# A change to a kernel

A Trainium2 kernel in raw Bass. Each change is traced through the code before it is run; then its result is given, and at the end why.

## The inputs

From the reference program:

~~~python
D_MODEL = 2048
BATCH = 1
SEQ = 256
DEPTH = 2
DEC_BATCH = 8
DEC_SEQ = 4
PAST_LEN = 2048
PAGE_SIZE = 128
N_MIXERS = 2
N_HG = (DEPTH + 1) // 2
N_GLA = DEPTH // 2
HG_KEY = 128
HG_HEADS = D_MODEL // HG_KEY
HG_VAL = D_MODEL // HG_HEADS
HG_DIM = HG_HEADS * HG_KEY
GLA_HEADS = 4
GLA_KEY_DIM = D_MODEL // 2
GLA_VAL_DIM = D_MODEL
GLA_KEY = GLA_KEY_DIM // GLA_HEADS
GLA_VAL = GLA_VAL_DIM // GLA_HEADS
GLA_RANK = 16
GLA_GATE_NORM = 16.0
GLA_IN = 2 * GLA_KEY_DIM + 2 * GLA_VAL_DIM + GLA_RANK
D_FF = 4 * D_MODEL
CHUNK = 64
ALPHA = (2.0 * DEPTH) ** 0.25
BETA = (8.0 * DEPTH) ** -0.25
EPS = 1e-5
kernel_name = "hgrn2_gla_adaln_deepnorm_step"
_drawn_inputs = setup_inputs
def setup_inputs(seed: int = 0) -> dict:
    key = jax.random.key(seed)
    ks = jax.random.split(key, 32)
    nrm = lambda k, shape, s: jax.random.normal(k, shape, jnp.float32) * s
    d_sc = D_MODEL ** -0.5
    hg_w_in = jnp.concatenate([
        nrm(ks[0], (N_HG, D_MODEL, HG_DIM), d_sc),
        nrm(ks[1], (N_HG, D_MODEL, HG_DIM), d_sc),
        nrm(ks[2], (N_HG, D_MODEL, HG_DIM), d_sc * BETA),
        nrm(ks[3], (N_HG, D_MODEL, HG_DIM), d_sc)], -1)
    gla_w_in = jnp.concatenate([
        nrm(ks[4], (N_GLA, D_MODEL, GLA_KEY_DIM), d_sc),
        nrm(ks[5], (N_GLA, D_MODEL, GLA_KEY_DIM), d_sc),
        nrm(ks[6], (N_GLA, D_MODEL, GLA_VAL_DIM), d_sc * BETA),
        nrm(ks[7], (N_GLA, D_MODEL, GLA_VAL_DIM), d_sc),
        nrm(ks[8], (N_GLA, D_MODEL, GLA_RANK), d_sc)], -1)
    return {
        "x_prompt": nrm(ks[9], (BATCH, SEQ, D_MODEL), 1.0),
        "x_sample": nrm(ks[10], (DEC_BATCH, DEC_SEQ, D_MODEL), 1.0),
        "state_hgrn": nrm(ks[11], (N_HG, DEC_BATCH, HG_HEADS, HG_KEY, HG_VAL), 0.5),
        "state_gla": nrm(ks[12], (N_GLA, DEC_BATCH, GLA_HEADS, GLA_KEY, GLA_VAL), 0.5),
        "c_prompt": nrm(ks[13], (BATCH, D_MODEL), 1.0),
        "c_sample": nrm(ks[14], (DEC_BATCH, D_MODEL), 1.0),
        "w_ada": nrm(ks[15], (DEPTH, D_MODEL, 6 * D_MODEL), d_sc * 0.5),
        "b_ada": nrm(ks[16], (DEPTH, 6 * D_MODEL), 0.02),
        "ln_w": 1.0 + nrm(ks[17], (DEPTH, 2, D_MODEL), 0.02),
        "ln_b": nrm(ks[18], (DEPTH, 2, D_MODEL), 0.02),
        "hg_w_in": hg_w_in,
        "hg_lb_raw": nrm(ks[19], (N_HG, HG_DIM), 0.5),
        "hg_norm_w": 1.0 + nrm(ks[20], (N_HG, HG_DIM), 0.02),
        "hg_w_out": nrm(ks[21], (N_HG, HG_DIM, D_MODEL), HG_DIM ** -0.5 * BETA),
        "gla_w_in": gla_w_in,
        "gla_w_gk2": nrm(ks[22], (N_GLA, GLA_RANK, GLA_KEY_DIM), GLA_RANK ** -0.5),
        "gla_b_gk": nrm(ks[23], (N_GLA, GLA_KEY_DIM), 0.1),
        "gla_norm_w": 1.0 + nrm(ks[24], (N_GLA, GLA_VAL_DIM), 0.02),
        "gla_w_out": nrm(ks[25], (N_GLA, GLA_VAL_DIM, D_MODEL), GLA_VAL_DIM ** -0.5 * BETA),
        "w_up": nrm(ks[26], (DEPTH, D_MODEL, D_FF), d_sc),
        "w_down": nrm(ks[27], (DEPTH, D_FF, D_MODEL), D_FF ** -0.5 * BETA),
    }
def setup_inputs(seed=0):
    import zlib
    import numpy as np
    out = dict(_drawn_inputs(seed))
    spreads = {}
    factors = {'hg_norm_w': 8.0, 'gla_norm_w': 8.0}
    for name, (base, spread) in spreads.items():
        noise = np.random.default_rng([zlib.crc32(name.encode()), seed]).standard_normal(out[name].shape)
        drawn = base * np.exp(spread * noise) if base else spread * noise
        out[name] = __import__('jax').numpy.asarray(drawn.astype(out[name].dtype))
    for name, factor in factors.items():
        out[name] = (out[name] * factor).astype(out[name].dtype)
    return out
~~~

## The kernel

This version passes the check below. Parts that the changes do not touch are left out, as marked.

~~~python
import numpy as np
import concourse.bass as bass
from concourse import mybir
F32 = mybir.dt.float32
F32R = mybir.dt.float32r
U8 = mybir.dt.uint8
ALU = mybir.AluOpType
ACT = mybir.ActivationFunctionType
P = 128
D = 2048
KB = D // P
TP, NB, TB = 256, 8, 4
# ... lines 13 to 19 left out
GLA_HEADS, GLA_K, GLA_V, GLA_RANK = 4, 256, 512, 16
# ... lines 21 to 26 left out
AHEAD = 3
ADA_W = 1024
class Stage:
    def __init__(self, before, iters, steps, ada=None, emptied_by="", lead=0, opening=None):
        self.before, self.iters, self.steps, self.lead = before, iters, steps, lead
# ... lines 32 to 35 left out
        order = [("w", g) for g in range(min(AHEAD, steps))]
        a = 0
        for s in range(max(steps, 1)):
# ... lines 39 to 41 left out
            if s + AHEAD < steps:
                order.append(("w", s + AHEAD))
# ... lines 44 to 52 left out
        self.opening = opening or order[:AHEAD] + [("lead", i) for i in range(lead)] + order[AHEAD:]
# ... lines 54 to 68 left out
    def bank_free(self, n, p):
# ... lines 70 to 74 left out
        while p < 0:
            st = st.before
            if st is None or not st.emptied_by:
# ... lines 78 to 92 left out
    def evicted(self, n, at):
        st, at = self, at - RING
        while at < 0:
            if isinstance(n, int) and n == 0:
                st = st.before
                if st is None:
# ... lines 99 to 119 left out
HG = Stage(None, HG_PAIRS, 16, {3: 3, 4: 3, 5: 3, 6: 3, 7: 4}, "AVAV", lead=4 * KB, opening=HG_OPENING)
HGO = Stage(HG, 1, 32, {0: 4, 1: 6, 2: 10, 3: 8, 4: 4}, emptied_by="V" * 8)
MLP0 = Stage(HGO, 4, 64, {s: 4 for s in range(0, 48, 6)}, "A" * 8 + "V" * 8, lead=KB, opening=MLP_OPENING)
LOW = Stage(MLP0, 1, 4, {0: 8, 1: 2, 2: 3, 3: 3}, emptied_by="A")
GLA = Stage(LOW, GLA_HEADS, 24, emptied_by="AAAAVV")
GLO = Stage(GLA, 1, 32, emptied_by="V" * 8)
# ... lines 126 to 134 left out
class Memory:
# ... lines 136 to 139 left out
    def put(self, name, shape, dtype=F32, at=None):
        size = int(np.prod(shape[1:])) * (1 if dtype == U8 else 4)
        size = (size + 31) // 32 * 32
        start = self.at if at is None else at
        assert start + size <= self.top, (name, start + size - self.top)
        t = self.nc.alloc_sbuf_tensor_at(name, list(shape), dtype, offset=start)
        if at is None:
            self.at = start + size
        return t
    def scratch(self, regions, items):
        out, spots = {}, [list(r) for r in regions]
        sized = [(int(np.prod(i[1][1:])) * (1 if U8 in i else 4), i) for i in items]
        for size, (name, shape, *dtype) in sorted(sized, key=lambda si: -si[0]):
# ... lines 153 to 155 left out
            out[name.split(".")[1]] = self.put(name.replace(".", "_"), shape, dtype[0] if dtype else F32, at=spot[0])
            spot[0] += size
        return out
def build_program(nc, A):
# ... lines 160 to 208 left out
    gl = mem.scratch([(mod_at, mod_at + 6 * KB * NSEQ * 4), (c_t_at, rstd_at),
                      (b_ada_at, b_ada_at + DEPTH * 6 * KB * 4), (half, act1), (act1, end)],
                     [("gl.sp", [P, GLA_V]), ("gl.low", [P, T])] + common("gl") + [
# ... lines 212 to 256 left out
    def mixer(m, loads, stores, own):
        names = ("gate_log gates_ready silu_soft silu_lin silu_exp exp_ready sums_ready "
                 "level_ready level_done level_read kd_exp kd_ready turned turned_read s_turned "
                 "s_turned_read s_split s_masked o_done o_read summed rstd_ready o_ready "
                 "att_set att_spread ps_done ps_read ps_stored ss_done ss_read or_done or_read qz_set sel_set").split() + own.split()
# ... lines 262 to 317 left out
    def _(sp):
# ... lines 319 to 324 left out
        def load(st, n, source):
            for at, (kind, i) in enumerate(st.items(n)):
# ... lines 327 to 336 left out
                elif kind == "lead" and st is HG and i >= 2 * KB:
# ... lines 338 to 375 left out
        run(HG, hg_tile, written_out=2)
        run(HGO, out_tile(hg_out))
        run(MLP0, mlp_tile(0))
        run(LOW, lambda n, kind, i: (ada_tile(1, i, 11 * ADA_W) if kind == "a" else
                                     weights(gla_in, i * 512, gla_in.shape[1] - 256)))
        run(GLA, gla_tile)
# ... lines 382 to 387 left out
    def _(pe):
# ... lines 389 to 517 left out
        def hg_level(n, L, prev):
# ... lines 519 to 539 left out
            for h in range(2):
                if L == 8:
                    last = mm(bank[:, h * P:(h + 1) * P], x[:, h, 0:P], x[:, h, P:TP], start=True, stop=True)
                    continue
# ... lines 544 to 641 left out
        def hg_step(n, s, own, prev):
            pn = n - 1
            if prev:
                if s == 1:
                    hg_level(pn, 7, False)
                elif s == 2:
                    hg_level(pn, 8, False)
                elif s == 3:
                    hg_turn(pn, 0)
                    hg_sample_turn(pn)
                elif s == 4:
                    hg_turn(pn, 1)
                    hg_read_out(pn)
                elif s == 5:
                    hg_out_head(pn, 0)
                elif s == 6:
                    hg_sum(pn, 0)
                    hg_prompt_state(pn)
                elif s == 7:
                    hg_out_head(pn, 1)
                elif s == 8:
                    hg_sum(pn, 1)
                if 8 <= s <= 11:
                    hg_sample_state(pn, s - 8, ADA_HG + n)
            if own:
                if s in HG.ada:
                    first = HG.first_ada(s)
                    if first == 0 and prev:
                        pe.wait_ge(H["level_read"], 9 * n - 1)
                    for i in range(first, first + HG.ada[s]):
                        ada(HG, n, i, i, b5, 0, i == 0)
                if s > 10:
                    hg_level(n, s - 10, prev)
                if s == 12:
                    if prev:
                        pe.wait_ge(H["ss_read"], 4 * n)
                    ada_turn(ADA_HG + n, [b7[:, 0:P], b7[:, P:2 * P]], hg["ada"])
        def hg_iteration(n):
            for s in range(16):
                gemm(HG, n, s, s // 4, s % 4, a_hi, a_lo, between=lambda: hg_step(n, s, True, True))
# ... lines 682 to 758 left out
        def ln1_ada(first, last):
            if first == 0:
                pe.wait_ge(mod_ready, ADA_MLP0 + MLP0.iters - 1)
            for i in range(first, last):
                ada(LOW, 0, i, i, b6, 0, i == 0)
        def mlp(st, event, with_ada):
            for n in range(st.iters):
                for s in range(64):
# ... lines 767 to 772 left out
                    elif n == st.iters - 1 and s == 58:
                        between = lambda: provisional_mean(1 if st is MLP0 else 3)
# ... lines 775 to 802 left out
        def gl_level(n, L, prev):
# ... lines 804 to 806 left out
            if L == 0:
                pe.wait_ge(panel_read["A"], GLA.emptied(n, 1)[1])
# ... lines 809 to 833 left out
        def gl_gate(n, j, prev):
            if j == 0:
                if prev:
                    pe.wait_ge(G["ps_read"], 2 * n)
                else:
                    pe.wait_ge(panel_read["A"], LOW.emptied(0, 0)[1])
# ... lines 840 to 842 left out
            mm(b6[:, 0:T], gl["gk2"][:, j, :], gl["low"][:, :],
               start=True, stop=True).then_inc(G["gk_done"], 1)
        def gl_turn_v(n, t):
            if t == 0:
                pe.wait_ge(panel_read["A"], GLA.emptied(n, 3)[1])
# ... lines 848 to 879 left out
        def gl_read_out(n, q):
            for b in (2 * q, 2 * q + 1):
                pe.wait_ge(G["s0_loaded"][b % 4], 32 * n + 16 * (b // 4 + 1))
            if q == 0:
                pe.wait_ge(G["kd_ready"], n + 1)
                pe.wait_ge(G["s_split"], 2 * n + 2)
            for b in range(2):
                for j in range(2):
                    g = 32 * (2 * b + j)
                    last = mm(b7[g:g + 32, :], gl_qw[:, j, b, 32 * q:32 * q + 32],
                              gl["s0"][:, (2 * q + b) % 4, j, :], start=q == 0, stop=q == 3, skip_group_check=True,
                              tile_position=(0, g))
            if q == 3:
                last.then_inc(G["or_done"], 1)
        def gl_sample(n, b):
            pe.wait_ge(G["s_masked"], 8 * n + b + 1)
            if b == 0:
                pe.wait_ge(G["level_read"], 9 * n + 9)
                pe.wait_ge(G["turned_read"], 3 * n + 3)
            else:
                pe.wait_ge(G["ss_read"], 8 * n + b)
            for j, bank in enumerate((b4, b5)):
                last = mm(bank[:, :], gl["ksm"][:, b % 2, j, :], gl["vs"][:, :], start=True, stop=True)
            last.then_inc(G["ss_done"], 1)
        def gl_sample_out(n):
            pe.wait_ge(G["s_split"], 2 * n + 2)
            pe.wait_ge(G["level_read"], 9 * n + 3)
            for v in range(4):
                mm(b6[:, 32 * v:32 * v + 32], gl["vs"][0:64, v * P:(v + 1) * P].bitcast(F32), gl["atts"][:, :], start=v == 0,
                   stop=False, skip_group_check=True)
            pe.wait_ge(G["or_read"], n + 1)
            pe.wait_ge(G["sel_set"], 1)
            for v in range(4):
                last = mm(b6[:, 32 * v:32 * v + 32], gl_os[:, v * P:(v + 1) * P],
                          gl["sel"][:, :, :, :].rearrange("p q b t -> p (q b t)"), start=False, stop=v == 3,
                          skip_group_check=True)
            last.then_inc(G["oi_done"], 1)
        def gl_out_block(n, v):
            bank = (b7, b6)[v % 2]
            if v == 0:
                pe.wait_ge(G["att_spread"], n + 1)
            if v == 1:
                pe.wait_ge(G["oi_read"], n + 1)
            if v >= 2:
                pe.wait_ge(G["o_read"], 4 * n + v - 1)
            mm(bank[:, 0:TP], gl["vt"][:, 0, v * P:(v + 1) * P], gl["att"][:, 0:2, :].rearrange("p a t -> p (a t)"),
               start=True, stop=False, skip_group_check=True)
            mm(bank[:, P:TP], gl["vt"][:, 1, v * P:(v + 1) * P], gl["att"][:, 2, :], start=False, stop=True,
               skip_group_check=True).then_inc(G["o_done"], 1)
        def gl_sum(n):
            pe.wait_ge(G["squared"], n + 1)
            pe.wait_ge(G["ss_read"], 8 * n + 8)
            for v in range(4):
                last = mm(b5[:, 0:T], ones[:, :], gl["v"][:, v, :], start=v == 0, stop=v == 3)
            last.then_inc(G["summed"], 1)
# ... lines 935 to 942 stand in the diff
                    gl_prompt_state(pn, 1)
                if s == 6:
                    pe.wait_ge(*((G["gk_read"], 2 * n + 2) if own else (G["ps_read"], 2 * pn + 2)))
                    gl_sample_out(pn)
                if 6 <= s <= 9:
                    gl_out_block(pn, s - 6)
                if s == 10:
                    gl_sum(pn)
            if own:
                if s == 2:
                    gl_gate(n, 0, prev)
                elif s == 4:
                    gl_gate(n, 1, prev)
                elif 11 <= s <= 19:
                    gl_level(n, s - 11, prev)
                if s == 17:
                    gl_turn_v(n, 0)
                    gl_turn_v(n, 1)
                elif s == 19:
                    gl_turn_vs(n)
                elif s == 20:
                    gl_turn_k(n)
                elif s == 22:
                    gl_prompt_state(n, 0)
                elif s == 23:
                    gl_read_out(n, 0)
                    gl_sample(n, 0)
        for s in range(4):
            if s:
                first = LOW.first_ada(s)
                ln1_ada(first, first + LOW.ada[s])
                pe.wait_ge(a_ready, a_at(3, s))
            gemm(LOW, 0, s, 0, s, a_hi, a_lo, blocks=(1,), between=None if s else first_chunk(3))
        ada_turn(ADA_LOW, [b7[:, 0:P], b7[:, P:2 * P]], ln["ada"])
        def gl_iteration(n, prev):
            for s in range(24):
                gemm(GLA, n, s, s // 4, s % 4, a_hi, a_lo, between=lambda: gl_step(n, s, True, prev))
        gl_iteration(0, False)
        for n in range(1, GLA_HEADS):
            gl_iteration(n, True)
        out_projection(GLO, lambda s: gl_step(GLA_HEADS, s, False, True), 4)
# ... lines 984 to 997 left out
    def _(act):
# ... lines 999 to 1001 left out
        def cast(st, n, g):
            slot, count = st.ring(n, "w", g)
            act.wait_ge(raw_loaded[slot], 16 * count)
            if not isinstance(n, int) or st.tile(n, g) >= SPLIT:
                act.wait_ge(tile_done, st.tile(n, g) - (SPLIT - 1))
            F(w_hi[:, st.split_slot(g)].rearrange("p k n -> p (k n)"), raw[:, slot, :], ACT.Copy).then_inc(hi_ready, 1)
# ... lines 1008 to 1020 left out
        def h_piece(i, e, n):
            first, last_kb = PIECES[n]
            if n >= 3:
                act.wait_ge(a_ready, A_BASE[e] + n - 1)
            act.wait_ge(ln_scaled, 5 * i + n + 1)
            h = ln["h"][:, first // 4 % 2]
            for kb in range(first, last_kb):
                last = F(h[:, kb % 4, 0:TP], z[:, kb, 0:TP], ACT.Identity, scale=c1[:, kb, 0:1], bias=c0[:, kb, 0:1])
            last.then_inc(a_float, 1)
            act.wait_ge(a_float, 4 + 5 * i + n + 1)
            act.wait_ge(a_sample, 4 + 5 * i + n + 1)
            F(a_hi[:, first:last_kb, :], h[:, first % 4:first % 4 + last_kb - first, :], ACT.Copy).then_inc(a_high, 1)
# ... lines 1033 to 1067 left out
        cast(HG, 0, 0)
        act.wait_ge(boot_turned, 13)
        quarter_h(0)
        cast(HG, 0, 1)
        quarter_h(1)
        for g in range(2, 6):
            cast(HG, 0, g)
# ... lines 1075 to 1078 left out
        cast(HG, 0, 6)
        quarter_h(2)
        cast(HG, 0, 7)
        cast(HG, 0, 8)
        quarter_copy(3)
        cast(HG, 0, 9)
        quarter_h(3)
        cast(HG, 0, 10)
        cast(HG, 0, 11)
# ... lines 1088 to 1172 left out
        def hg_step(n, s, own, prev):
# ... lines 1174 to 1200 left out
            if own:
# ... lines 1202 to 1219 left out
        def hg_iteration(n, last_n=False):
            for s in range(16):
                cast(HG, n, s + AHEAD)
                hg_step(n, s, True, True)
# ... lines 1224 to 1230 left out
        def hg_opening():
            cast(HG, 0, 12)
            hg_gate(0, HG_FIRST.index((0, 3)), first_panel(0))
            cast(HG, 0, 13)
# ... lines 1235 to 1238 left out
            cast(HG, 0, 14)
# ... lines 1240 to 1243 left out
            cast(HG, 0, 15)
            for L in range(1, 7):
                level_exp(H, hg, 0, L)
                if L >= 5:
                    cast(HG, 0, 11 + L)
            for h in range(2):
                hg_load(0, h)
            cast(HG, 0, 18)
# ... lines 1252 to 1262 left out
        def out_projection(st, tail):
# ... lines 1264 to 1266 left out
            for s in range(32):
                cast(st, 0, s + AHEAD)
# ... lines 1269 to 1274 left out
        def hg_out_projection():
# ... lines 1276 to 1280 left out
            cast(HGO, 0, 3)
# ... lines 1282 to 1284 left out
            cast(HGO, 0, 4)
            hg_turned(pn, 0)
            hg_sample_turned(pn)
            cast(HGO, 0, 5)
# ... lines 1289 to 1291 left out
            cast(HGO, 0, 6)
            hg_rstd(pn, 0)
            hg_out(pn, 1)
            cast(HGO, 0, 7)
            hg_rstd(pn, 1)
            hg_prompt_state(pn)
            act.wait_ge(H["o_ready"], 2 * HG_PAIRS)
            split_o(3)
            cast(HGO, 0, 8)
            act.wait_ge(ada_used, HGO.ada_tile(0, 2 * KB))
            act.wait_ge(ada_turned, ADA_HGO - 1)
            F(hg["ada"][:, :], b5[:, :], ACT.Copy).then_inc(ada_copied, 1)
            for s in range(6, 32):
                cast(HGO, 0, s + AHEAD)
                if s in (9, 11):
                    hg_store(pn, (s - 9) // 2)
                early_squares(0, s)
        def square(i, n, first, last):
            act.wait_ge(ln_centered, 6 * i + n + 1)
            F(mlp_b["sq"][:, first:last, :], z[:, first:last, :], ACT.Square).then_inc(ln_squared, 1)
        def early_squares(i, s):
            if s == 28:
                mixer_stores(act, i)
                square(i, 0, 0, 4)
            elif s == 30:
                square(i, 1, 4, 8)
            elif s == 31:
                square(i, 2, 8, 12)
                square(i, 3, 12, 14)
        hg_out_projection()
        def filler_copy(used, count, to):
            act.wait_ge(ada_used, used)
            act.wait_ge(ada_turned, count - 1)
            F(to, b6[:, 0:256], ACT.Copy).then_inc(ada_copied, 1)
        def layer_norm(i, e, casts=None):
            square(i, 4, 14, 15)
            square(i, 5, 15, 16)
            act.wait_ge(ln_parts, i + 1)
            F(rstd[:, :], b5[:, 0:T], ACT.Copy, scale=1.0 / 32).then_inc(ln_parts_out, 1)
            act.wait_ge(ln_spread, i + 1)
            step(F(rstd[:, :], rstd[:, :], ACT.Ln, bias=eps[:, :]))
            F(rstd[:, :], rstd[:, :], ACT.Exp, scale=-0.5).then_inc(ln_rstd, 1)
            if e is None:
                return
            h_piece(i, e, 0)
# ... lines 1337 to 1350 stand in the diff
                if not (last_n and st is MLP1 and s + AHEAD >= 64):
                    cast(st, n, s + AHEAD)
                if with_ada and opening and s == 4:
                    filler_copy(MLP0.a0 + KB, ADA_LN0, mlp_b["ada"][:, 0:256])
                if s % 4 == 0 and (8 if opening else 4) <= s <= 32 or opening and s == 7:
                    p = s // 4 - 1
                    panel_done(st, n, s - 1)
                    r = mlp_b["r"][:, p % 2]
                    if p >= 2:
                        act.wait_ge(act_ready, act_base[e] + 8 * n + p - 1)
                    F(r, panel(st, p), ACT.Relu).then_inc(panel_read["A"], 1)
                    act.wait_ge(panel_read["A"], st.emptied(n, p)[1])
                    F(act_hi[:, 2 * p:2 * p + 2, :], r, ACT.Square).then_inc(act_high, 1)
                if with_ada and s == 49:
                    act.wait_ge(ada_used, st.ada_tile(n, st.n_ada))
                    act.wait_ge(ada_turned, ADA_MLP0 - 1 + n)
                    F(mlp_b["ada"][:, :], b4[:, :], ACT.Copy).then_inc(ada_copied, 1)
                if last_n and s >= 32:
                    early_squares(1 if st is MLP0 else 3, s - 32)
        def mlp_stage(st, e, with_ada):
            mlp(st, e, 0, with_ada)
            with act.Fori(1, st.iters - 1) as n:
                mlp(st, e, n, with_ada)
            mlp(st, e, st.iters - 1, with_ada, last_n=True)
        layer_norm(0, 2, MLP0)
        mlp_stage(MLP0, 2, True)
        layer_norm(1, 3, LOW)
        def gl_load(n, b):
            act.dma_start(gl["s0"][:, b % 4], gl_state[cols(n, 1), b].rearrange("h k j v -> (h k) j v")
                          ).then_inc(G["s0_loaded"][b % 4], 16)
        def gl_store(n, b):
            act.wait_ge(G["ss_read"], 8 * n + b + 1)
            act.dma_start(gl_state_out[cols(n, 1), b].rearrange("h k j v -> (h k) j v"), gl["s1"][:, b % 2]
                          ).then_inc(G["s_stored"][b % 2], 16)
        def gl_state_copy(n, j):
            act.wait_ge(G["ps_done"], 2 * n + j + 1)
            F(gl["sp"][:, :], b6[:, :], ACT.Copy).then_inc(G["ps_read"], 1)
            act.wait_ge(G["ps_read"], 2 * n + j + 1)
            act.dma_start(A["new_gla_prompt"][0, 0].rearrange("h (j k) v -> h k j v", j=2)[cols(n, 1), :, j, :]
                          .rearrange("h k v -> (h k) v"), gl["sp"][:, :]).then_inc(G["ps_stored"], 16)
        def gl_step(n, s, own, prev):
            pn = n - 1
            if prev:
                if s == 1:
                    act.wait_ge(G["ps_stored"], 16 * (2 * pn + 1))
                    gl_state_copy(pn, 1)
                if s == 0:
# ... lines 1398 to 1405 stand in the diff
                if s == 6:
                    act.wait_ge(G["oi_done"], pn + 1)
                    F(o_buf[:, cols(4 * pn, 4), TP:T], b6[:, 0:128].rearrange("p (v t) -> p v t", v=4), ACT.Copy
                      ).then_inc(G["oi_read"], 1)
                for v, at in enumerate((6, 7, 8, 9)):
                    if s == at:
                        act.wait_ge(G["o_done"], 4 * pn + v + 1)
                        F(o_buf[:, cols(4 * pn + v, 1), 0:TP].rearrange("p a t -> p (a t)"), (b7, b6)[v % 2][:, 0:TP],
                          ACT.Copy).then_inc(G["o_read"], 1)
                if s == 9:
                    act.wait_ge(G["att_set"], 1)
                    act.wait_ge(G["o_read"], 4 * pn + 4)
                    F(gl["v"][:, :, :], o_buf[:, cols(4 * pn, 4), :], ACT.Square).then_inc(G["squared"], 1)
                if s == 10:
                    head_rstd(G, pn + 1, b5, GLA_V)
            if own:
                if s == 0:
                    if prev:
                        act.wait_ge(G["gk_done"], 2 * n)
                    act.dma_start(gl["gk2"][P - GLA_RANK:P], A["gla_w_gk2"][0].rearrange("r (a c) -> r a c", c=P)
                                  [:, cols(2 * n, 2), :]).then_inc(G["gk2_loaded"], 16)
                if s in (2, 4):
                    j = (s - 2) // 2
                    act.wait_ge(G["gk_done"], 2 * n + j + 1)
                    F(gl["x"][:, 0, j], b6[:, 0:T], ACT.Identity, bias=vec[:, cols(48 + 2 * n + j, 1)]
                      ).then_inc(G["gk_read"], 1)
                if s == 5:
                    act.wait_ge(G["gk_read"], 2 * n + 2)
                    gate_soft(G, gl, n)
                    panel_done(GLA, n, 3)
                    F(gl["q"][:, :, :], panel(GLA, 0), ACT.Copy, scale=GLA_K ** -0.5).then_inc(panel_read["A"], 1)
                elif s == 8:
                    panel_done(GLA, n, 7)
                    F(gl["k"][:, :, :], panel(GLA, 1), ACT.Copy).then_inc(panel_read["A"], 1)
                elif s in (12, 16):
                    j = (s - 12) // 4
                    panel_done(GLA, n, s - 1)
                    F(gl["v"][:, 2 * j:2 * j + 2, :], panel(GLA, 2 + j), ACT.Copy).then_inc(panel_read["A"], 1)
                elif s == 20:
                    panel_done(GLA, n, 19)
                    silu_soft(G, gl["g"][:, 0:2, :], panel(GLA, 4))
                elif s == 21:
                    silu_exp(G, 2 * n + 1, gl["g"][:, 0:2, :])
                if not prev and 8 <= s <= 11:
                    gl_load(0, s - 8)
# ... lines 1451 to 1470 left out
        def gl_iteration(n, prev):
            for s in range(24):
                cast(GLA, n, s + AHEAD)
                gl_step(n, s, True, prev)
            panel_done(GLA, n, 23)
            silu_soft(G, gl["g"][:, 2:4, :], panel(GLA, 5))
        filler_copy(LOW.a0 + KB, ADA_LOW, ln["ada"][:, :])
        panel_done(LOW, 0, 3)
        F(gl["low"][:, :], main[:, LOW.bank(0) + 1, 0:T], ACT.Copy).then_inc(panel_read["A"], 1)
# ... lines 1480 to 1487 left out
        out_projection(GLO, lambda s: gl_step(GLA_HEADS, s, False, True))
# ... lines 1489 to 1504 left out
    def _(dve):
# ... lines 1506 to 1508 left out
        def split(st, n, g):
            slot, _ = st.ring(n, "w", g)
            dve.wait_ge(hi_ready, st.tile(n, g) + 1)
            s = st.split_slot(g)
            V.tensor_tensor(w_lo[:, s].rearrange("p k n -> p (k n)"), raw[:, slot, :],
                            w_hi[:, s].rearrange("p k n -> p (k n)").bitcast(F32), ALU.subtract).then_inc(lo_ready, 1)
# ... lines 1515 to 1598 left out
        split(HG, 0, 0)
        quarter_h(0)
        split(HG, 0, 1)
        quarter_h(1)
        for g in range(2, 6):
            split(HG, 0, g)
        quarter_update(2)
        quarter_terms(2, 3)
        split(HG, 0, 6)
        quarter_h(2)
        split(HG, 0, 7)
        split(HG, 0, 8)
        quarter_update(3)
        quarter_terms(3, 4)
        split(HG, 0, 9)
        quarter_h(3)
        split(HG, 0, 10)
        split(HG, 0, 11)
# ... lines 1617 to 1735 left out
        def hg_scale(pn, h):
            dve.wait_ge(H["rstd_ready"], 2 * pn + h + 1)
            o = o_buf[:, cols(2 * pn + h, 1), :].rearrange("p a t -> p (a t)")
            step(V.tensor_tensor(o, o, rstd[:, :], ALU.mult))
            V.scalar_tensor_tensor(out=o, in0=o, scalar=vec[:, cols(KB + 2 * pn + h, 1)], in1=hg["g"][:, h],
                                   op0=ALU.mult, op1=ALU.mult).then_inc(H["o_ready"], 1)
        def hg_step(n, s, own, prev):
            pn = n - 1
            if prev:
                if s == 1:
                    level_mul(H, hg, pn, 8)
                if s <= 2:
                    hg_read(pn, s + 6, True)
                if s == 2:
                    silu_mul(H, 2 * pn + 2, hg["g"][:, :, :], panel(HG, 3), HG, pn, 3)
                    hg_key_mul(pn)
                if s == 3:
                    hg_spread(pn)
                if s == 4:
                    hg_sample_split(pn)
                if s == 5:
                    hg_masked(pn)
                if 8 <= s <= 11:
                    hg_state(pn, s - 8, (b4, b7, b5, b7)[s - 8])
                if s in (6, 8):
                    hg_scale(pn, (s - 6) // 2)
            if own:
                if s == 5:
                    hg_gate(n)
                elif s == 7:
                    hg_gates(n)
                elif s == 8:
                    silu_lin(H, 2 * n + 1, hg["q"][:, :, :], panel(HG, 1))
                elif s == 9:
                    silu_mul(H, 2 * n + 1, hg["q"][:, :, :], panel(HG, 1), HG, n, 1)
                if s >= 10:
                    level_mul(H, hg, n, s - 9)
                    hg_read(n, s - 10, prev)
                if s == 13:
# ... lines 1775 to 1780 stand in the diff
            if last_n:
                dve.wait_ge(a_high, a_at(1, 0))
                V.tensor_tensor(ol[:, :, :], o_buf[:, 0:4, :], hg["oh"][:, :, :].bitcast(F32), ALU.subtract
                                ).then_inc(a_ready, 1)
            silu_lin(H, 2 * n + 2, hg["g"][:, :, :], panel(HG, 3))
        def hg_opening():
            split(HG, 0, 12)
            hg_gate(0)
            split(HG, 0, 13)
            silu_lin(H, 1, hg["q"][:, :, :], first_panel(1))
            hg_gates(0)
            silu_mul(H, 1, hg["q"][:, :, :], first_panel(1), HG, 0, 1)
            split(HG, 0, 14)
            split(HG, 0, 15)
            dve.wait_ge(masks_set, 1)
            for L in range(1, 7):
                level_mul(H, hg, 0, L)
                hg_read(0, L - 1, False)
                if L >= 5:
                    split(HG, 0, 11 + L)
            split(HG, 0, 18)
            mod_update(0, 2 * KB, 1, ADA_HG, [b7])
            V.memset(hg["qz"][:, :, :, :], 0.0).then_inc(H["qz_set"], 1)
            for h in range(2):
                for b in range(2):
                    g = 32 * (2 * h + b)
                    last = V.tensor_copy(hg["sel"][:, h, :, b, :], ident[:, g:g + 4 * TB].rearrange("p (q t) -> p q t", t=TB))
            last.then_inc(H["sel_set"], 1)
            level_mul(H, hg, 0, 7)
            silu_lin(H, 2, hg["g"][:, :, :], panel(HG, 3))
        hg_opening()
        tally.start("hg_dve")
        with dve.Fori(1, HG_PAIRS - 1) as n:
            tally.at(n, 1)
            hg_iteration(n)
        tally.end(HG_PAIRS - 2)
        hg_iteration(HG_PAIRS - 1, last_n=True)
        def residual(st, n, p, layer, gate, j):
            src = panel(st, p)
# ... lines 1820 to 1855 left out
        def early_norm(i, e, s):
# ... lines 1857 to 1860 left out
            if s == 26 and e is not None:
                layer, which = divmod(i, 2)
                w, b = lnv[:, 0, layer, which, :], lnv[:, 1, layer, which, :]
                nl, shift = (i + 1) // 2, 3 * ((i + 1) % 2)
                sc = mod[:, nl, (shift + 1) * KB:(shift + 2) * KB, :]
                sh = mod[:, nl, shift * KB:(shift + 1) * KB, :]
# ... lines 1867 to 1884 left out
        def out_projection(st, tail, e, layer):
            for c in range(3):
                low_part(e, c, o_buf[:, 4 * c:4 * c + 4, :])
            for s in range(32):
                split(st, 0, s + AHEAD)
# ... lines 1890 to 1902 left out
        def hg_out_projection():
# ... lines 1904 to 1909 left out
            split(HGO, 0, 3)
# ... lines 1911 to 1913 left out
            split(HGO, 0, 4)
            hg_spread(pn)
            hg_sample_split(pn)
            split(HGO, 0, 5)
            split(HGO, 0, 6)
            hg_scale(pn, 0)
            split(HGO, 0, 7)
            hg_scale(pn, 1)
            low_part(1, 3, o_buf[:, 12:16, :])
            split(HGO, 0, 8)
            hg_masked(pn)
            mod_update(1, 0, 2, ADA_HGO, [b7[:, 0:256], b7[:, 256:512]])
            for s in range(6, 32):
                split(HGO, 0, s + AHEAD)
# ... lines 1928 to 1936 left out
        def layer_norm(i, e, splits=None):
            def shift(first, last):
                step(V.tensor_tensor(z[:, first:last, :], z[:, first:last, :],
                                     mu[:, :].unsqueeze(1).to_broadcast([P, last - first, T]), ALU.subtract))
            def scale(first, last):
                V.tensor_tensor(z[:, first:last, :], z[:, first:last, :],
                                rstd[:, :].unsqueeze(1).to_broadcast([P, last - first, T]), ALU.mult).then_inc(ln_scaled, 1)
            dve.wait_ge(ln_delta, i + 1)
            step(V.tensor_scalar(mu[:, :], b7[:, 0:T], 1.0 / D, None, ALU.mult))
            ds = mlp_b["ds"][:, :]
            step(V.tensor_tensor(ds, mu[:, :], mu[:, :], ALU.mult))
            dve.wait_ge(ln_var, i + 1)
            V.scalar_tensor_tensor(out=rstd[:, :], in0=b4[:, 0:T], scalar=1.0 / D, in1=ds, op0=ALU.mult, op1=ALU.subtract
                                   ).then_inc(ln_spread, 1)
            shift(0, 4)
            dve.wait_ge(ln_rstd, i + 1)
            if e is None:
                for c in range(4):
                    if c:
                        shift(4 * c, 4 * c + 4)
                    scale(4 * c, 4 * c + 4)
                return
            def piece(n):
                first, last = PIECES[n]
                scale(first, last)
                if n >= 3:
                    dve.wait_ge(a_ready, A_BASE[e] + n - 1)
                dve.wait_ge(ln_scaled, 5 * i + n + 1)
                sample_h(first, last)
            def low(n):
                first, last = PIECES[n]
                dve.wait_ge(a_high, A_BASE[e] + n + 1)
                V.tensor_tensor(a_lo[:, first:last, :], ln["h"][:, first // 4 % 2, first % 4:first % 4 + last - first, :],
                                a_hi[:, first:last, :].bitcast(F32), ALU.subtract).then_inc(a_ready, 1)
            piece(0)
            piece(1)
            low(0)
            shift(4, 8)
            low(1)
            piece(2)
            shift(8, 12)
# ... lines 1978 to 1993 stand in the diff
                if not (last_n and st is MLP1 and s + AHEAD >= 64):
                    split(st, n, s + AHEAD)
                if with_ada and opening and s == 6:
                    mod_update(1, 16, 1, ADA_LN0, [b7])
                if s % 4 == 0 and (8 if opening else 4) <= s <= 32 or opening and s == 7:
                    p = s // 4 - 1
                    r = mlp_b["r"][:, p % 2]
                    dve.wait_ge(act_high, act_base[e] + 8 * n + p + 1)
                    step(V.tensor_tensor(r, r, r, ALU.mult))
                    V.tensor_tensor(act_lo[:, 2 * p:2 * p + 2, :], r, act_hi[:, 2 * p:2 * p + 2, :].bitcast(F32),
                                    ALU.subtract).then_inc(act_ready, 1)
                if s % 4 == 0 and s > 32:
                    if s == 36:
                        dve.wait_ge(z_ready, 1 if st is MLP0 else 3)
                    dve.wait_ge(tile_done, st.tile(n, s - 1) + 1)
                    residual(st, n, s // 4 - 1, layer, 5, s // 4 - 9)
                if with_ada and s == 54:
                    mod_update(1, 16 * n + 24, 2, ADA_MLP0 + n, [b6[:, 0:256], b6[:, 256:512]])
                if last_n and s >= 32:
                    early_norm(*((1, 3) if st is MLP0 else (3, None)), s - 32)
            if last_n:
                last_panel(st, n, 15, layer, 5, 1 if st is MLP0 else 3)
            else:
                dve.wait_ge(tile_done, st.tile(n, 63) + 1)
                residual(st, n, 15, layer, 5, 7)
        def mlp_stage(st, e, layer, with_ada, name):
            mlp(st, e, 0, layer, with_ada)
            tally.start(name)
            with dve.Fori(1, st.iters - 1) as n:
                tally.at(n, 1)
                mlp(st, e, n, layer, with_ada)
            tally.end(st.iters - 2)
            mlp(st, e, st.iters - 1, layer, with_ada, last_n=True)
        layer_norm(0, 2, MLP0)
        mlp_stage(MLP0, 2, 0, True, "mlp0_dve")
        layer_norm(1, 3, LOW)
        mod_update(1, 88, 1, ADA_LOW, [b7])
        def gl_read(n, L, prev):
            if L == 0 and prev:
# ... lines 2033 to 2076 left out
        def gl_step(n, s, own, prev):
            pn = n - 1
            if prev:
                if s == 0:
                    silu_mul(G, 2 * pn + 2, gl["g"][:, 2:4, :], panel(GLA, 5), GLA, pn, 5)
# ... lines 2082 to 2088 left out
                    step(V.tensor_tensor(o, o, rstd[:, :].unsqueeze(1).to_broadcast([P, 4, T]), ALU.mult))
                    for v in range(4):
                        o = o_buf[:, cols(4 * pn + v, 1), :].rearrange("p a t -> p (a t)")
                        last = V.scalar_tensor_tensor(out=o, in0=o, scalar=vec[:, cols(2 * KB + 4 * pn + v, 1)],
                                                      in1=gl["g"][:, v], op0=ALU.mult, op1=ALU.mult)
                    last.then_inc(G["o_ready"], 1)
            if own:
                if s == 6:
                    t1, t2, pre = gl["x"][:, 0], gl["x"][:, 1], gl["pre"][:, :, :]
                    dve.wait_ge(G["gate_log"], n + 1)
                    step(V.scalar_tensor_tensor(out=pre, in0=t1, scalar=0.0, in1=t2, op0=ALU.min, op1=ALU.subtract))
                    step(V.tensor_scalar(pre, pre, 1.0 / GATE_NORM, None, ALU.mult))
                    if prev:
                        dve.wait_ge(G["or_done"], n)
                    V.memset(gl["suf"][:, :, :], 0.0).then_inc(G["gates_ready"], 1)
                if 11 <= s <= 18:
                    level_mul(G, gl, n, s - 10)
                if 11 <= s <= 19:
                    gl_read(n, s - 11, prev)
                if s == 19:
                    gl_key_mul(n)
                elif s == 20:
                    silu_lin(G, 2 * n + 1, gl["g"][:, 0:2, :], panel(GLA, 4))
                    gl_spread(n)
                elif s == 21:
                    silu_mul(G, 2 * n + 1, gl["g"][:, 0:2, :], panel(GLA, 4), GLA, n, 4)
                    sample_split(G, 2 * n + 1, [(gl["vs"][32:64, :], b6[32:64, :])])
                elif s == 22:
                    sample_split(G, 2 * n + 2, [
                        (gl["ks"][64:96].rearrange("p j c -> p (j c)"), b7[64:96, 0:256])])
                    dve.wait_ge(G["s_split"], 2 * n + 2)
                    if prev:
                        dve.wait_ge(G["ss_done"], 8 * n)
                    gl_mask(n, 0)
                    gl_mask(n, 1)
                elif s == 23:
                    if prev:
                        for stored in G["s_stored"]:
                            dve.wait_ge(stored, 64 * n)
# ... lines 2128 to 2133 stand in the diff
        V.memset(gl["gk2"][:, :, :], 0.0).then_inc(G["gk2_set"], 1)
        for b in range(2):
            one, two = (ident[:, 32 * (2 * b + j):32 * (2 * b + j) + 16].rearrange("p (q t) -> p q t", t=TB)
                        for j in range(2))
            last = V.tensor_tensor(gl["sel"][:, :, b, :], one, two, ALU.add)
        last.then_inc(G["sel_set"], 1)
        V.memset(gl["att"][:, :, :], 0.0).then_inc(G["att_set"], 1)
        V.memset(gl["near"][:, :, :], 0.0)
        V.memset(gl["atts"][:, :], 0.0).then_inc(G["att_set"], 1)
        gl_iteration(0, False)
        tally.start("gl_dve")
        with dve.Fori(1, GLA_HEADS) as n:
            tally.at(n, 1)
            gl_iteration(n, True)
        tally.end(GLA_HEADS - 1)
        out_projection(GLO, lambda s: gl_step(GLA_HEADS, s, False, True), 4, 1)
        layer_norm(2, 5, MLP1)
        mlp_stage(MLP1, 5, 1, False, "mlp1_dve")
        layer_norm(3, None)
        for g in range(12):
            c, i = divmod(g, 3)
            r = P if i < 2 else TS
            dve.wait_ge(y_turned, g + 1)
            V.tensor_copy(yout[0:r, i, c * 512:(c + 1) * 512], main[0:r, g % 4, :]).then_inc(y_read, 1)
    @block.gpsimd
    def _(pool):
        nc.gpsimd.memset(ones[:, :], 1.0)
        nc.gpsimd.memset(eps[:, :], EPS).then_inc(boot_set, 1)
        def sums(M, buf, n, steps_before):
            for L in range(1, 9):
                pool.wait_ge(M["exp_ready"], 8 * n + L)
                pre1, pre2 = (halves(buf["pre"], L, second) for second in (False, True))
                suf1 = halves(buf["suf"], L, False)
                nc.gpsimd.tensor_tensor(suf1, suf1, last_of(pre2), ALU.add).then_inc(pool_step, 1)
                pool.wait_ge(pool_step, steps_before + 8 * n + L)
                nc.gpsimd.tensor_tensor(pre2, pre2, last_of(pre1), ALU.add).then_inc(M["sums_ready"], 1)
        pool_steps = 0
        def step(instruction):
            nonlocal pool_steps
# ... lines 2173 to 2175 left out
        def feature_sum(i, before):
            for j in range(EARLY // 2):
                pool.wait_ge(z_done, before + j + 1)
                for kb in (2 * j, 2 * j + 1):
                    if kb == 0:
                        continue
# ... lines 2182 to 2213 left out
        self.engine, self.sem, self.count, self.turn = engine, sem, 0, 0
# ... lines 2215 to 2219 left out
        self.name, self.before = name, self.count
# ... lines 2221 to 2254 left out
~~~

## The check

Each version is built for the chip and then run in the instruction-level simulator with its race detector on. The run must end, and the outputs must be finite and agree with the reference within bounds. A version can fail by a data race, a semaphore race, a deadlock, NaN or inf, wrong values, a read of memory that it has not written, or a refusal by the build. The simulator fills memory that was never written with NaN and refuses most reads of bytes that still belong to an earlier tile.

## Change 1, to the kernel above

~~~diff
--- before.py
+++ after.py
@@ -935,8 +935,8 @@
         def gl_step(n, s, own, prev):
             pn = n - 1
             if prev:
-                if s in (1, 3, 5):
-                    gl_read_out(pn, (s + 1) // 2)
+                if s in (1, 4, 5):
+                    gl_read_out(pn, 1 if s == 1 else s - 2)
                 if s <= 6:
                     gl_sample(pn, s + 1)
                 if s == 0:
@@ -1337,14 +1337,17 @@
             h_piece(i, e, 1)
             cast(casts, 0, 3)
             h_piece(i, e, 2)
+            if casts is LOW:
+                h_piece(i, e, 3)
+                h_piece(i, e, 4)
+                for g in range(4, 7):
+                    cast(LOW, 0, g)
+                return
             cast(casts, 0, 4)
             h_piece(i, e, 3)
             cast(casts, 0, 5)
-            if casts is not LOW:
-                cast(casts, 0, 6)
+            cast(casts, 0, 6)
             h_piece(i, e, 4)
-            if casts is LOW:
-                cast(casts, 0, 6)
         def mlp(st, e, n, with_ada, last_n=False):
             opening = isinstance(n, int) and n == 0
             for s in range(4 if opening else 0, 64):
@@ -1398,8 +1401,10 @@
                     silu_exp(G, 2 * pn + 2, gl["g"][:, 2:4, :])
                 if s <= 7:
                     gl_store(pn, s)
-                    if s < 4 or own:
-                        gl_load(*((pn, s + 4) if s < 4 else (n, s - 4)))
+                    if s < 4:
+                        gl_load(pn, s + 4)
+                if own and 5 <= s <= 8:
+                    gl_load(n, s - 5)
                 if s == 5:
                     act.wait_ge(G["or_done"], pn + 1)
                     F(gl_os, b7[:, :], ACT.Copy).then_inc(G["or_read"], 1)
@@ -1775,6 +1780,10 @@
                     mod_update(0, 8 * n + 2 * KB, 1, ADA_HG + n, [b7])
         def hg_iteration(n, last_n=False):
             for s in range(16):
+                if s in (10, 11):
+                    hg_step(n, s, True, True)
+                    split(HG, n, s + AHEAD)
+                    continue
                 split(HG, n, s + AHEAD)
                 hg_step(n, s, True, True)
             level_mul(H, hg, n, 7)
@@ -1978,16 +1987,21 @@
             split(splits, 0, 3)
             low(2)
             piece(3)
+            if splits is LOW:
+                shift(12, 16)
+                low(3)
+                piece(4)
+                low(4)
+                for g in range(4, 7):
+                    split(LOW, 0, g)
+                return
             split(splits, 0, 4)
             shift(12, 16)
             low(3)
             piece(4)
             split(splits, 0, 5)
-            if splits is not LOW:
-                split(splits, 0, 6)
+            split(splits, 0, 6)
             low(4)
-            if splits is LOW:
-                split(splits, 0, 6)
         def mlp(st, e, n, layer, with_ada, last_n=False):
             opening = isinstance(n, int) and n == 0
             for s in range(4 if opening else 0, 64):
@@ -2128,6 +2142,10 @@
                     gl_state(n, 0)
         def gl_iteration(n, prev):
             for s in range(24):
+                if s in (11, 12):
+                    gl_step(n, s, True, prev)
+                    split(GLA, n, s + AHEAD)
+                    continue
                 split(GLA, n, s + AHEAD)
                 gl_step(n, s, True, prev)
             silu_lin(G, 2 * n + 2, gl["g"][:, 2:4, :], panel(GLA, 5))
~~~

### Trace

1. Hunks in order.
 - PE `gl_step`: the read-outs of the previous head move from s = 1, 3, 5 to s = 1, 4, 5. Touches b7, `gl["s0"]` slots, `s0_loaded`, `or_done`.
 - ACT `layer_norm`: for LOW, `h_piece` 3 and 4 come before casts 4 to 6. Touches `a_high`, `a_float`, `hi_ready`, w_hi.
 - ACT `gl_step`: the next head's loads move from s = 4..7 to s = 5..8. Touches `gl["s0"]`, `s0_loaded`.
 - DVE `hg_iteration`: at s = 10, 11 the step precedes the split.
 - DVE `layer_norm`: for LOW, `low(3)`, `piece(4)`, `low(4)` come before splits 4 to 6.
 - DVE `gl_iteration`: at s = 11, 12 the step precedes the split.

2. Read-out indices. `1 if s == 1 else s - 2` gives q = 1, 2, 3 at s = 1, 4, 5. q = 0 stays at s = 23, so the b7 group still runs start at q = 0, stop at q = 3, each once. Each q reads slots `(2 * q + b) % 4`: q = 0 slots 0, 1; q = 1 slots 2, 3; q = 2 slots 0, 1 (b = 4, 5); q = 3 slots 2, 3 (b = 6, 7). Between s = 3 and s = 4 the printed PE calls are `gl_sample` on b4 and b5 and the gate on b6; `gl_out_block` first touches b7 at s = 6. The group stays whole.

3. Does any load overwrite a slot before PE has read it? Within head pn, ACT at s = 0..3 waits `ss_read` >= 8pn + s + 1 in `gl_store`, then loads b = s + 4 into slot s. Slots 0, 1 were read by q = 0, ahead of `gl_sample(n, 0)` on PE. Slots 2, 3 need q = 1: it is issued at PE s = 1 before `gl_sample(pn, 2)`, whose `ss_done` leads to `ss_read` 8pn + 3. Matmuls complete in program order, as the Trainium skill says in "TensorE: Matmul & The Clock Gate". These loads are ordered.

4. The next head's load is the sharper question. With q = 2 at s = 4, it precedes `gl_sample(pn, 5)` but no longer `gl_sample(pn, 4)`. The old load at s = 4 waited only 8pn + 5, which would not cover q = 2. The new `gl_load(n, 0)` is at s = 5, after `gl_store(pn, 5)` has waited 8pn + 6, reached only through sample 5. With pn = 0: the wait is 6, sample 5 at PE s = 4, q = 2 ahead of it. Slot 1 at s = 6 has wait 7. Slot 2 at s = 7 has wait 8; q = 3 is at PE s = 5 before sample 6 (count 7), so it is covered. Slot 3 at s = 8 has no wait of its own, but ACT passed 8pn + 8 at s = 7. DVE's use of slot b in the state is behind the same `ss_read` count. Closed, for pn = 0, 1, 2 alike.

5. Are all loads still issued exactly once? The new `if own and 5 <= s <= 8` stands at the indentation of `if s == 5` inside `if prev`, so head 0 gets only `if not prev and 8 <= s <= 11`. Heads 1 to 3 get four loads each at s = 5..8. In the GLO tail own is False, so only s < 4 loads. Per slot the count is 32 per head: q = 2 waits 32pn + 32 on slots 0 and 1, loads issued at ACT s = 0, 1. A load for head n raises it only after those waits have passed. Head n's q = 0 waits 32n + 16, set by loads at s = 5, 6. No starvation.

6. Can ACT and PE now block each other? ACT s = 5 waits 8pn + 6 and then `or_done`, given by q = 3 at PE s = 5. q = 3 needs loads b = 6, 7 from ACT s = 2, 3. PE tile 5 needs cast 5, done at ACT s = 2. No cycle. `gl["suf"]` is cleared by DVE at s = 6 after `or_done`, still behind q = 3.

7. LOW layer norm, counts. ACT order is h2, h3, h4, casts 4, 5, 6. `h_piece(3)` waits `a_ready` base + 2 (low 0, low 1), `ln_scaled` and `a_sample` from `piece(3)`. DVE does split 3, `low(2)`, `piece(3)`, `low(3)`. `low(3)` waits `a_high` base + 4, from h3. `piece(4)` waits base + 3, from `low(2)`; `h_piece(4)` the same. `low(4)` waits base + 5, from h4. Split 3 needs cast 3, which precedes h2. None of the printed waits in these pieces is on PE, so the chain ends.

8. Could delaying casts 4 to 6 starve PE? Tiles 0 to 3 of LOW need casts 0 to 3 and the a chunks, all now ahead. Cast 4 waits `tile_done` of an earlier tile, whose operands are ready. Casts 4 to 6 keep their order, so `hi_ready` and `lo_ready` still match `st.tile`. The h half reused by `piece(4)` is still behind `low(2)`. The ring and SPLIT values are in left-out lines, but the delayed casts only lose dependants among the pieces.

9. HG swap, s = 10. Before the step, splits up to 12 are done. `level_mul(n, 1)` then `hg_read(n, 0)`; the read needs a level PE issues no later than s = 11, whose tile was split at DVE s = 8. At s = 11, splits up to 13 are done, and `hg_read(n, 1)` needs PE s = 11, tile 11. ACT's exps for these come behind casts 13 or 14, which wait for older tiles of PE, not for split 13 or 14. Raw eviction for those casts concerns tiles at least AHEAD earlier. No cycle.

10. GLA swap, s = 11. `gl_read(n, 0)` needs PE s = 11; splits up to 13 are done. s = 12: level 1 at PE s = 12 waits for `level_mul` 1 from DVE s = 11; splits up to 14 are done. PE 13 needs split 13, done at DVE s = 10. Even an exp placed behind cast 16 would want raw tile 13 or older released. The bodies of `gl_read` and `level_mul` are left out; the printed trip numbers leave slack of at least one tile.

11. Do the swaps unguard w_lo? `split` waits `hi_ready` >= tile + 1, and that cast waits `tile_done` >= tile - (SPLIT - 1), so the old w_lo slot is retired however late the split runs. DVE `step` counts hold, since `split` raises `lo_ready` only.

12. Weighing. The riskiest new access is the DMA into `gl["s0"]` slot 0 for head n, against the q = 2 read-out now at s = 4; it is closed by `act.wait_ge(G["ss_read"], 8 * n + b + 1)` in `gl_store(pn, 5)` before the moved load. The remaining doubt is a hang through left-out waits in the two DVE swaps. The forecast is a pass.

Verdict before the run: it passes the check (chance of passing: 91 in 100).

### Result

The version passed the check. It also gave the right result on a Trainium2 chip.

## Why change 1 passed

A near version failed with a data race:

~~~text
RaceCondition: Single-core race (core 0)
WRITE(gl_s0_112) without proper synchronization with prior op READ(gl_s0_112) which is PE instruction #13992, but this WRITE is only synchronized with PE instructions through #13979. The current op is SDMA packets on HWDGE queue of Activation (qActDynamicHW) engines 0,1,2,3,4,5,6,7,8,9,10,11,12,13,14,15 (#70 on engine 0).
Prior Instruction I-18614 :  PE Matmult wait:S[gl_s0_loaded1]>=32 out=[dt.float32@bank7_set:[[512, 32], [1, 512]]] in=[dt.float32@gl_s0_112_set:[[4096, 128], [1, 512]], dt.float32@gl_suf_121_set+64:[[576, 128], [1, 32]]] start_tensor_calc=False stop_tensor_calc=False tile_size=(128, 32) tile_position=(0, 0) 
[cut]
~~~

From that version to this one:

~~~diff
--- before.py
+++ after.py
@@ -1402,6 +1402,8 @@
                 if s <= 7:
                     gl_store(pn, s)
-                    if s < 4 or own:
-                        gl_load(*((pn, s + 4) if s < 4 else (n, s - 4)))
+                    if s < 4:
+                        gl_load(pn, s + 4)
+                if own and 5 <= s <= 8:
+                    gl_load(n, s - 5)
                 if s == 5:
                     act.wait_ge(G["or_done"], pn + 1)
~~~

The tight spot is slot 0 of `gl["s0"]`. PE reads it for q = 2 (b = 4), now at s = 4, ahead of `gl_sample(pn, 5)`. ACT refills it for the next head at s = 5, after `gl_store(pn, 5)` has waited `ss_read` >= 8pn + 6. That count needs sample 5, which PE issues after the q = 2 matmuls. The Trainium skill, in "TensorE: Matmul & The Clock Gate", has matmuls complete in program order, so the slot is free.

The near version issued `gl_load(n, 0)` at s = 4, behind only 8pn + 5. That covers sample 4, issued at PE s = 3, before q = 2. The message fits. The matmul waits `gl_s0_loaded1` >= 32 and writes bank 7 with neither start nor stop at tile position (0, 0), which is q = 2 of head 0 on slot 0. The write is a DMA on the Activation queue, ordered with PE only through #13979, while the read is #13992. That #13979 belongs to tile 3, after sample 4 and before q = 2, is likely.

In the kernel before the change q = 2 stood at s = 3, ahead of sample 4, so the same 8pn + 5 protected it. Slots 1, 2 and 3 now load at s = 6, 7 and 8, when ACT has passed 8pn + 7, 8pn + 8 and 8pn + 8. The deciding rule comes from the code and the message: where another engine reads the slot and no barrier stands between, a refill must come behind a wait on a count raised by or after the slot's last reader.

The trace in hindsight. The forecast was right. Step 4 decided it: it found that the old load's 8pn + 5 would not cover q = 2 at s = 4, and closed the moved load with 8pn + 6. The near version's message confirms the first half. The chip's right result settles the hang doubt of step 12 for this build. Step 8 on the ring and SPLIT values, step 9 on where level 0 is issued, and step 10 on `gl_read` and `level_mul` rested on left-out lines. Step 4's remark on DVE's use of the slot also rested on the unprinted state code.

To carry over. When a read of a ring slot moves later on one engine, recount the semaphore value that the slot's next refill waits for, and check that the instruction raising it is issued after the moved read.
